# A change to a kernel

A Trainium2 kernel in raw Bass. Each change is traced through the code before it is run; then its result is given, and at the end why.

## The inputs

From the reference program:

~~~python
D_MODEL = 1024
BATCH = 1
SEQ = 512
DEPTH = 1
DEC_BATCH = 1
DEC_SEQ = 64
PAST_LEN = 256
EPS = 1e-6
F32 = jnp.float32
CHUNK = 64
N_PAST_CHUNKS = 8
BAND = (N_PAST_CHUNKS + 1) * CHUNK
WINDOW = N_PAST_CHUNKS * CHUNK
H_A = 8
DH_A = 64
WIDTH_A = H_A * DH_A
REL_CLIP = 128
H_B = 4
DK_B = 32
DV_B = 64
WIDTH_B = H_B * DV_B
GATE_RANK = 16
GATE_TAU = 16.0
H_C = 4
P_C = 64
WIDTH_C = H_C * P_C
N_GROUPS_C = 2
D_STATE = 64
CONV_W = 4
CONV_CH = WIDTH_C + 2 * N_GROUPS_C * D_STATE
D_MIX = WIDTH_A + WIDTH_B + WIDTH_C
IN_SPLIT = (WIDTH_A, WIDTH_A, WIDTH_A,
            H_B * DK_B, H_B * DK_B, WIDTH_B, GATE_RANK, WIDTH_B,
            WIDTH_C, CONV_CH, H_C)
IN_COLS = sum(IN_SPLIT)
N_EXPERT_GROUPS = 4
EXPERTS_PER_GROUP = 4
N_EXPERTS = N_EXPERT_GROUPS * EXPERTS_PER_GROUP
TOP_K_IN_GROUP = 2
D_EXPERT = 256
kernel_name = 'hybrid_streaming_encoder_step'
~~~

The reference program's inputs, by name, type and shape:

~~~text
x_prompt: float32 [1, 512, 1024]
x_sample: float32 [1, 64, 1024]
cache_k_a: float32 [1, 1, 256, 8, 64]
cache_v_a: float32 [1, 1, 256, 8, 64]
state_gla: float32 [1, 1, 4, 32, 64]
state_conv: float32 [1, 1, 3, 512]
state_ssm: float32 [1, 1, 4, 64, 64]
norm1_w: float32 [1, 1024]
w_in: float32 [1, 1024, 3092]
rel_bias_table: float32 [1, 8, 257]
gla_w_gate_up: float32 [1, 16, 128]
gla_b_gate: float32 [1, 128]
gla_norm_w: float32 [1, 64]
ssm_conv_w: float32 [1, 4, 512]
ssm_conv_b: float32 [1, 512]
ssm_dt_bias: float32 [1, 4]
ssm_a_log: float32 [1, 4]
ssm_d: float32 [1, 4]
ssm_norm_w: float32 [1, 256]
w_out: float32 [1, 1024, 1024]
norm2_w: float32 [1, 1024]
router_group_w: float32 [1, 1024, 4]
router_group_b: float32 [1, 4]
router_expert_w: float32 [1, 1024, 16]
router_expert_b: float32 [1, 16]
exp_w_gate: float32 [1, 16, 1024, 256]
exp_w_up: float32 [1, 16, 1024, 256]
exp_w_down: float32 [1, 16, 256, 1024]
final_norm_w: float32 [1024]
~~~

## The kernel

This version passes the check below. Parts that the changes do not touch are left out, as marked.

~~~python
from contextlib import ExitStack
import concourse.bass as bass
import numpy as np
from concourse import mybir
from concourse.alu_op_type import AluOpType as ALU
ACT = mybir.ActivationFunctionType
AX = mybir.AxisListType
F32 = mybir.dt.float32
I32 = mybir.dt.int32
U32 = mybir.dt.uint32
BF16 = mybir.dt.bfloat16
P = 128
def encoder_layer(nc, ins, outs):
# ... lines 14 to 17 left out
    D = x_prompt.shape[2]
    SEQ, DEC = x_prompt.shape[1], x_sample.shape[1]
    KD = D // P
    NT = SEQ // P + 1
    TOK = SEQ + DEC
    ROWS = [P] * (NT - 1) + [DEC]
    T0 = [P * i for i in range(NT)]
    HA, DH = cache_k.shape[3], cache_k.shape[4]
    WA = HA * DH
    PAST = cache_k.shape[2]
    HB, DK, DV = state_gla.shape[2:]
    HC, PC, NS = state_ssm.shape[2:]
    TAPS, CH = conv_w.shape[1:]
    NE, _, FE = exp_gate.shape[1:]
    NG = rg_w.shape[2]
    EG = NE // NG
    RANK = gate_up.shape[1]
# ... lines 35 to 37 left out
    CAP = 96
    ROUNDS = TOK // CAP
# ... lines 40 to 48 left out
    assert (D, SEQ, DEC, PAST, CLIP) == (1024, 512, 64, 256, 128) and WA == 512 and CH == 512
    C_Q, C_K, C_V = 0, WA, 2 * WA
    C_BQ = 3 * WA
    C_BK = C_BQ + HB * DK
    C_BV = C_BK + HB * DK
    C_LR = C_BV + HB * DV
    C_OG = C_LR + RANK
    C_Z = C_OG + HB * DV
    C_XBC = C_Z + HC * PC
    C_DT = C_XBC + CH
    COLS = C_DT + HC
    with ExitStack() as ctx:
        sems = {}
        def S(name):
            if name not in sems:
                sems[name] = ctx.enter_context(nc.semaphore(name))
            return sems[name]
        place = [0]
        def sb(name, shape, dt=F32, at=None):
            size = int(np.prod(shape[1:])) * mybir.dt.size(dt)
            size += (-size) % 32
            if at is None:
                at = place[0]
                place[0] += size
            return nc.alloc_sbuf_tensor_at(name, shape, dt, offset=base + at), at, at + size
        base = -(-nc.sbuf_base // 32) * 32
        SLOT_W = 532
        NSLOT = 3
        wring, _, _ = sb("weight_ring", [P, NSLOT, KD * SLOT_W])
        down, down_at, down_end = sb("down_ring", [P, 2, FE // P * D])
        ident, _, _ = sb("ident", [P, P])
        triu, _, _ = sb("triu", [P, P])
        striu, _, _ = sb("striu", [P, P])
        ones, _, _ = sb("ones", [P, P])
        par, _, _ = sb("params_T", [P, 64])
# ... lines 84 to 89 stand in the diff
        iot, _, e = sb("iota", [P, 2, P], I32, at=mixT_at + 4 * WA // P * TOK)
        lvf, _, e = sb("level_compare", [P, 3, P], at=e)
        prow, _, e = sb("params_rows", [64, P], at=e)
        assert e <= mixT_at + 4 * KD * TOK
        stage, stage_at, _ = sb("stage", [P, 2, D])
        mixer_at = place[0]
        kB, _, _ = sb("gla_kT", [P, TOK])
        qB, _, _ = sb("gla_qT", [P, TOK])
        bcum, _, _ = sb("gla_b", [P, TOK])
        wup, _, _ = sb("gla_w_up", [RANK, HB * DK])
        qbd, _, _ = sb("gla_q_blocks", [P, HB, P])
        qE, qE_at, e = sb("gla_q_decayed", [P, 2, HB, P // 2], at=place[0])
        qk, _, e = sb("gla_qk", [P, P], at=e)
        hsel, _, e = sb("gla_head_of_row", [P, HB], at=e)
        place[0] = qE_at + 8 * HB * P
        assert e <= place[0]
        kE, _, _ = sb("gla_k_decayed", [P, 2, P])
        dif, _, _ = sb("gla_exponents", [P, 2, P])
        att, _, _ = sb("gla_scores", [P, HB, P])
        qs, _, _ = sb("gla_q_from_start", [P, P])
        kd, _, _ = sb("gla_k_to_end", [P, P])
        kdn, _, _ = sb("gla_k_to_end_nat", [P, P])
        Sg, _, _ = sb("gla_state", [P, 2, HB, DV])
        bv, _, _ = sb("gla_v", [P, NT, HB * DV])
        ogz, _, _ = sb("gates", [P, NT, HB * DV + HC * PC])
        lmask, _, _ = sb("level_masks", [P, 8, P], mybir.dt.uint8)
        gv, _, _ = sb("gla_o", [P, HB * DV])
        gt, _, _ = sb("gla_o_tmp", [P, HB * DV])
        xpre, _, e = sb("conv_in", [P, CH // P, TOK + 6], at=down_at)
        ctmp, _, e = sb("conv_sum", [P, 2, TOK + 4], at=e + (-e) % 32)
        thx, _, e = sb("conv_tanh", [P, TOK + 4], at=e + (-e) % 32)
        assert e <= down_end
        h2T, h2T_at, e = sb("h2T", [P, 2, KD, P], at=down_at + 4 * (FE // P) * D)
        assert e <= down_end
        xnat, _, _ = sb("xB_nat", [P, 3 * P])
        dec, _, _ = sb("ssd_decay", [P, HC, P])
        cbm, _, _ = sb("ssd_cb", [P, 2, P])
        xdt, _, _ = sb("ssd_x_dt", [P, HC, PC])
        xw, _, _ = sb("ssd_x_w", [P, HC, PC])
        xD, _, _ = sb("ssd_x_skip", [P, HC, PC])
        hst, _, _ = sb("ssd_state", [P, 2, 2, PC])
        yv, _, _ = sb("ssd_y", [P, HC * PC])
        yt, _, _ = sb("ssd_tmp", [P, HC * PC])
        xc, xc_at, xc_end = sb("conv_out", [P, CH // P, TOK + 4])
        ckT, _, e = sb("att_cached_kT", [P, WA // P, PAST], at=xc_at)
        cv, _, e = sb("att_cached_v", [P, PAST // P, WA], at=e)
        assert e <= xc_end
        qT, qT_at, _ = sb("att_qT", [P, WA // P, TOK])
        kT, kT_at, kT_end = sb("att_kT", [P, WA // P, TOK])
        V, V_at, _ = sb("att_v", [P, NT, WA])
        gth, _, _ = sb("gates_tanh", [P, NT, 512], at=V_at)
        mixer_end = place[0]
        rtab, _, _ = sb("bias_table", [HA, 2 * CLIP + 1], at=qT_at)
        xrel, _, e = sb("bias_table_long", [HA, 384], at=qT_at + 1056)
        xlast, _, e = sb("x_last_tile", [P, D], at=e)
        assert e <= kT_at
        gtmp, _, e = sb("gla_tmp", [P, 2, TOK], at=kT_at)
        lrT, _, e = sb("gla_lowrank", [RANK, TOK], at=e)
        lrn, _, e = sb("gla_lowrank_nat", [P, NT, RANK], at=e)
        assert e <= kT_end
        knat, _, e = sb("att_k_nat", [P, NT, WA], at=hT_at)
        assert e <= hT_end
        bias, _, e = sb("att_bias", [P, HA, 2 * P], at=down_at)
        assert e <= down_at + 4 * (FE // P) * D
        x1, x1_at, e = sb("x1", [P, 2, D], at=mixer_at)
        w2b, _, e = sb("norm2_b", [P, D], at=e)
        Pm, _, e = sb("att_p", [P, 2, 512], at=e)
        PT, _, e = sb("att_pT", [P, 2, 512], at=e)
        ye, _, e2 = sb("expert_y", [P, YBUF, D], at=x1_at)
        assert e2 <= e
        h2, h2_at, e = sb("h2", [P, 2, D], at=e)
        sg, _, e2 = sb("expert_silu", [P, 2, FE], at=h2_at)
        hid, _, e2 = sb("expert_hidden", [P, 2, FE], at=e2)
        hidT, _, e2 = sb("expert_hiddenT", [P, 2, FE // P, P], at=e2)
        assert e2 <= e
        lgt, _, e = sb("router_logits", [P, NT, NG + NE], at=e)
        ones_b, _, e = sb("ones_bf16", [P, P], BF16, at=e)
        before_b, _, e = sb("earlier_bf16", [P, P], BF16, at=e)
        tokid, _, e = sb("token_parts", [P, NT, 3], BF16, at=e)
        trash, _, e = sb("trash_row", [P, OWN, 2], at=e)
        idw, _, e = sb("token_and_weight", [P, NT, 2, 2], I32, at=e)
        wq, _, e = sb("slot_weight", [P, PASSES, 2], I32, at=e)
        more_id, _, e = sb("more_token_and_weight", [P, 2], I32, at=e)
        picked, _, e = sb("picked", [P, NT, NE], BF16, at=e)
        place_e, _, e = sb("place_or_none", [P, NT, NE], at=e)
        idp, _, e = sb("token_sum", [P, 2, 2], at=e)
        rid, _, e = sb("rows_to_add", [P, PASSES + 1], I32, at=e)
        onehot, _, e = sb("slot_one_hot", [P, 2, NT, P], BF16, at=e)
        gu2, gu2_at, e = sb("gate_up_2", [P, 2 * KD * FE], at=e)
        assert e <= xc_at, (e, xc_at)
        xg, _, _ = sb("expert_x", [P, 2, D], at=h2T_at)
        xgT, _, e = sb("expert_xT", [P, 2, KD, P], at=xc_at)
        assert e <= xc_end
        gu1, _, e = sb("gate_up_1", [P, 2 * KD * FE], at=hT_at)
        assert e <= hT_end
        gu5, _, e = sb("gate_up_5", [P, 2 * KD * FE], at=mixT_at)
        assert e <= stage_at
        dn0, _, _ = sb("down_0", [P, FE // P * D], at=stage_at)
        dn2, _, _ = sb("down_2", [P, FE // P * D], at=qT_at)
        dn3, _, _ = sb("down_3", [P, FE // P * D], at=kT_at)
        dn4, _, _ = sb("down_4", [P, FE // P * D], at=V_at)
        rw, _, _ = sb("router_w", [P, KD, NG + NE])
        rb, _, _ = sb("router_b", [P, NG + NE])
        desc, _, _ = sb("router_order", [P, 4])
        ebase, _, _ = sb("expert_base", [P, NE])
        ri, _, _ = sb("router_index", [P, 64], I32)
        slot_i, _, _ = sb("slot_iota_i", [P, CAP], I32)
        slot_f, _, _ = sb("slot_iota", [P, CAP])
        zmap, _, _ = sb("empty_slots", [ROUNDS * NE, CAP, 2], I32)
        dtw, _, _ = sb("dt_work", [P, 10, NT * HC])
        rt, _, _ = sb("router", [P, 16, NT, NE])
        assert base + place[0] <= nc.sbuf_usable_end
        A_SSQ, A_MS, A_RS, A_MH = 0, 8, 16, 24
# ... lines 203 to 210 left out
        bank = [ctx.enter_context(nc.psum_tensor(f"bank{b}", [P, 512], F32)) for b in range(8)]
        relpos_d = nc.dram_tensor("relative_bias", [HA, 384], F32, kind="Internal").ap()
# ... lines 213 to 215 left out
        G1, G2, GCW, GCB, GBG, GGN, GSN, GCS = 0, 8, 16, 32, 36, 37, 38, 40
        NPAR = 52
# ... lines 218 to 225 left out
        def tile_x(i, lo=0, hi=None):
            hi = D if hi is None else hi
            return x_prompt[0, T0[i]:T0[i] + P, lo:hi] if i < NT - 1 else x_sample[0, :, lo:hi]
        def x_in(i):
            r = ROWS[i]
            if i < 2:
                return stage[0:r, i, :]
            if i < 4:
                return V[:, :, :].rearrange("p i c -> p (i c)")[0:r, (i - 2) * D:(i - 1) * D]
            return xlast[0:r, :]
        assert NT == 5
        groups = [(C_BQ, 512 + RANK), (C_XBC, CH), (C_OG, 512), (C_Q, WA), (C_K, WA), (C_V, WA)]
        G_B, G_XBC, G_OG, G_Q, G_K, G_V, G_WO0, G_WO1, G_EXP = range(9)
# ... lines 239 to 304 left out
        def nkeys(i):
            return T0[i] + P if i < NT - 1 else PAST + DEC
        def cols(i):
            c = T0[i] + (3 if i == NT - 1 else 0)
# ... lines 309 to 311 left out
        def full(eng, key):
            b, n, _ = fills[key]
            eng.wait_ge(S(f"bank{b}_full"), n)
            return bank[b]
        def filled(eng, key):
            full(eng, key)
        def drained(eng, key):
            b, _, n = fills[key]
            eng.wait_ge(S(f"bank{b}_free"), n)
        def free(ins, key):
            ins.then_inc(S(f"bank{fills[key][0]}_free"), 1)
        def values_done(eng, p):
            i, j = divmod(p, PAIRS)
            if j == PAIRS - 1:
                filled(eng, ("ao", i))
# ... lines 327 to 329 left out
        def _(pe):
            mm, tr = nc.tensor.matmul, nc.tensor.transpose
            def fill(key, b):
                if count[b] > 0:
                    pe.wait_ge(S(f"bank{b}_free"), count[b])
                count[b] += 1
                full_count[b] += 1
                fills[key] = (b, full_count[b], count[b])
                return bank[b]
            def done(ins, key):
                ins.then_inc(S(f"bank{fills[key][0]}_full"), 1)
            pe.wait_ge(S("consts"), 1)
# ... lines 342 to 362 stand in the diff
                return last
            def proj_nat(w, c0, n, i, b):
                for k in range(KD):
                    last = mm(bank[b][0:ROWS[i], 0:n], hT[:, k, T0[i]:T0[i] + ROWS[i]], w[:, k, c0:c0 + n],
                              start=(k == 0), stop=(k == KD - 1))
                return last
            def landed(g):
# ... lines 370 to 382 stand in the diff
                    for i in range(NT):
                        if i // (NT - 1) == n:
                            r = ROWS[i]
                            drained(pe, ("bv", i))
                            last = tr(o[0:RANK, T0[i] - n * SEQ:T0[i] - n * SEQ + r], lrn[0:r, i, :], ident[0:r, 0:r])
                    done(last, ("lr", n))
            def gla_gate_up():
# ... lines 390 to 392 left out
                for n, half in enumerate(HALVES):
                    o = fill(("gate", n), 2 + n)
                    done(mm(o[:, 0:HALF], wup[:, :], lrT[:, half], start=True, stop=True), ("gate", n))
            landed(G_XBC)
            w = ring(G_XBC, CH)
            for j in range(4):
                for n, half in enumerate(HALVES):
                    fill(("xbc", j, n), n)
                    done(proj_T(w, j * P, P, half, n), ("xbc", j, n))
# ... lines 402 to 406 left out
            def attention_projections():
# ... lines 408 to 412 left out
                landed(G_OG)
                w = ring(G_OG, 512)
                for i in range(NT):
                    o = fill(("ogz", i), turn_bank())
# ... lines 417 to 483 left out
            def conv_state():
                drained(pe, ("xbc", 3, 0))
                drained(pe, ("xbc", 3, 1))
# ... lines 487 to 537 left out
            def ssd(i):
# ... lines 539 to 552 left out
                rows = [slice(g * NS, (g + 1) * NS) for g in range(2)]
# ... lines 554 to 582 left out
            pe.wait_ge(S("zeroed"), 1)
            drained(pe, "s0T")
            drained(pe, ("bv", NT - 1))
            drained(pe, ("bv", NT - 2))
            drained(pe, ("bk", 0))
            drained(pe, ("bk", 1))
# ... lines 589 to 610 left out
            def scores(p):
# ... lines 612 to 618 left out
                rows = [slice(h * DH, (h + 1) * DH) for h in range(2)]
# ... lines 620 to 751 left out
            def expert_in(q):
                pe.wait_ge(S(f"xg{q % 2}_in"), 16 * (q // 2 + 1))
# ... lines 754 to 779 left out
            def expert_down(q):
                drained(pe, ("hT", q))
                both = experts_of(q)
                for e in (both[0], both[-1]):
                    s, n = down_home[e]
                    pe.wait_ge(S(f"down{s}_in"), 16 * n)
# ... lines 786 to 808 left out
            fullest = pe.value_load(ri[0:1, 60:61], min_val=0, max_val=TOK)
            for key in [("xgT", PASSES - 1, 0), ("xgT", PASSES - 1, 1), ("gu", PASSES - 2), ("hT", PASSES - 2),
                        ("hT", PASSES - 1), ("ye", PASSES - 1, 0), ("ye", PASSES - 1, 1)]:
                drained(pe, key)
            with pe.If(fullest > CAP):
                with pe.Fori(0, MORE) as t:
                    pe.wait_ge(S("more_x"), (t + 1) * 16)
                    for k in range(KD):
                        last = tr(bank[k // 4][:, k % 4 * CAP:(k % 4 + 1) * CAP], xg[0:CAP, 0, k * P:(k + 1) * P],
                                  ident[0:CAP, 0:CAP])
# ... lines 819 to 822 left out
                    for k in range(KD):
                        last = mm(bank[2][0:CAP, :], xgT[:, 0, k, 0:CAP], w[:, k], start=(k == 0), stop=(k == KD - 1))
                    last.then_inc(S("more_up"), 1)
                    pe.wait_ge(S("more_hidden"), t + 1)
                    for j in range(FE // P):
                        last = tr(bank[4][:, j * CAP:(j + 1) * CAP], hid[0:CAP, 0, j * P:(j + 1) * P], ident[0:CAP, 0:CAP])
                    last.then_inc(S("more_hidden_turned"), 1)
                    pe.wait_ge(S("more_hiddenT"), t + 1)
                    for hf in range(2):
                        for j in range(FE // P):
                            last = mm(bank[6 + hf][0:CAP, :], hidT[:, 0, j, 0:CAP],
                                      down[:, 0, j * D + hf * 512:j * D + (hf + 1) * 512],
                                      start=(j == 0), stop=(j == FE // P - 1))
                    last.then_inc(S("more_down"), 1)
            pe.nop()
        @block.sync
# ... lines 839 to 859 stand in the diff
            load(small[:, A_DTB:A_DTB + HC], bc(dt_bias, HC), "ssd_params_in")
            load(small[:, A_D:A_D + HC], bc(d_skip, HC), "ssd_params_in")
            load(wup[:, :], gate_up[0], "wup_in")
            for h in range(HC):
                at = (2 * (h % 2) + h // 2) * NS
                load(yt[0:PC, at:at + NS], state_ssm[0, 0, h], "state_in")
            for g in (1, 2):
                c, w = groups[g]
                load(ring(g, w), w_in[0, :, c:c + w].rearrange("(k p) c -> p k c", p=P), f"w{g}_in")
            sp.wait_ge(S("zeroed"), 1)
            for h in range(HB):
                load(Sg[h * DK:(h + 1) * DK, 1, h, :], state_gla[0, 0, h], "gla_state_in")
            load(map_d.rearrange("(p c) two -> p (c two)", p=ROUNDS * NE), zmap[:, :, :].rearrange("p c two -> p (c two)"),
                 "map_empty")
            load(h2_d[TOK:TOK + SPARE, :], x_prompt[0, 0:SPARE, :], "trash_in")
            load(x1_d[TOK:TOK + SPARE, :], x_prompt[0, 0:SPARE, :], "trash_in")
            load(rw[:, :, 0:NG], rg_w[0].rearrange("(k p) c -> p k c", p=P), "router_in")
            load(rw[:, :, NG:NG + NE], re_w[0].rearrange("(k p) c -> p k c", p=P), "router_in")
            load(rb[:, 0:NG], bc(rg_b, NG), "router_in")
# ... lines 879 to 885 stand in the diff
                src = (w_in[0, :, groups[g][0]:groups[g][0] + WA] if g <= G_V
                       else w_out[0, :, (g - G_WO0) * 512:(g - G_WO0 + 1) * 512])
                load(ring(g, 512), src.rearrange("(k p) c -> p k c", p=P), f"w{g % NSLOT}_in")
            drained(sp, ("goT", NT - 1))
            drained(sp, ("syT", NT - 1))
            drained(sp, ("stT", 1))
            sp.wait_ge(S("states_out"), 16 * (2 * HB + 4 + 2))
            for i in range(2):
                load(x1[0:ROWS[i], i, :], tile_x(i), f"x{i}_in")
            load(w2b[:, :], bc(norm2_w, D), "norm_rows_in")
            def load_gate_up(e):
                dst = gate_up_of(e)
                for half, part in ((slice(0, KD // 2), "early"), (slice(KD // 2, KD), "late")):
                    for u, src in ((0, exp_gate), (1, exp_up)):
                        load(dst[:, u, half], src[0, e].rearrange("(k p) f -> p k f", p=P)[:, half], arrival(e, part)[0])
            def load_down(e):
                s = down_home[e][0]
                load(DOWN[s].rearrange("p (j d) -> p j d", j=FE // P), exp_down[0, e].rearrange("(j p) d -> p j d", p=P),
                     f"down{s}_in")
            load_gate_up(LOADS[2])
            filled(sp, last_use[G_V])
# ... lines 907 to 919 left out
            filled(sp, last_use[G_WO1])
# ... lines 921 to 936 left out
            fullest = sp.value_load(ri[0:1, 60:61], min_val=0, max_val=TOK)
            drained(sp, ("ye", PASSES - 1, 1))
            with sp.If(fullest > CAP):
                with sp.Fori(0, MORE) as t:
                    dst = wring[:, 0, 0:2 * KD * FE].rearrange("p (u k f) -> p u k f", u=2, k=KD)
                    e = t % NE
                    for u, w in ((0, exp_gate), (1, exp_up)):
                        sp.dma_start(dst[:, u], w[0, bass.ds(e, 1)].rearrange("o (k p) f -> p (o k) f", p=P)
# ... lines 945 to 953 left out
            for i in range(NT):
                load(x_out(i), x1_d[T0[i]:T0[i] + ROWS[i], :], f"x{i}_in")
        @block.gpsimd
        def _(pool):
            chain = [0]
            def link(ins):
                chain[0] += 1
                ins.then_inc(S("pool_chain"), 1)
                pool.wait_ge(S("pool_chain"), chain[0])
            g = nc.gpsimd
            link(g.memset(ones[:, :], 1.0))
            link(g.affine_select(out=triu[:, :], in_=ones[:, :], pattern=[[1, P]], compare_op=ALU.is_ge, fill=0.0,
                                 base=0, channel_multiplier=-1))
            link(g.affine_select(out=striu[:, :], in_=ones[:, :], pattern=[[1, P]], compare_op=ALU.is_gt, fill=0.0,
                                 base=0, channel_multiplier=-1))
            g.tensor_tensor(ident[:, :], triu[:, :], striu[:, :], ALU.subtract).then_inc(S("consts"), 1)
# ... lines 970 to 997 stand in the diff
            filled(pool, ("cst", 1))
            pool.wait_ge(S("conv_out"), 4)
            src = bass.AP(tensor=relpos_d.tensor, offset=0, ap=[[1, P], [384, HA], [1, 2 * P]])
            g.dma_start(bias[:, :, :], src).then_inc(S("bias_in"), 16)
            for i in range(NT):
                r = ROWS[i]
                pool.wait_ge(S("q_blocks"), i + 1)
                for n, m in enumerate(levels(i)[:-1]):
                    c = n_lev[i] - i + n
                    pool.wait_ge(S("E"), c + 1)
                    if c >= 2:
                        filled(pool, lev_key[c - 2])
                    e_ = halves(dif[:, c % 2, 0:r], m)[:, :, 1, :]
                    g.tensor_tensor(qE[:, c % 2, :, 0:r // 2].rearrange("p h (n m) -> p h n m", m=m),
                                    later(qbd[:, :, 0:r], m), e_.unsqueeze(1).broadcast_to([P, HB, r // (2 * m), m]),
                                    ALU.mult).then_inc(S("q_decayed"), 1)
                if i:
                    filled(pool, ("lev", i - 1, len(levels(i - 1)) - 1))
                g.tensor_tensor(qk[:, 0:r], qB[:, T0[i]:T0[i] + r], kB[:, T0[i]:T0[i] + r], ALU.mult).then_inc(S("qk"), 1)
                drained(pool, ("xn", i))
                x = xnat[0:r, 0:2 * P].rearrange("p (h c) -> p h c", h=HC)
                def scaled(dst, col):
                    return g.tensor_tensor(dst[0:r, :, :], x,
                                           small[0:r, col:col + HC].unsqueeze(2).broadcast_to([r, HC, PC]), ALU.mult)
                if i:
                    filled(pool, ("ya", i - 1))
# ... lines 1024 to 1029 left out
                inv_rms(A_GS, A_GR, HB, r, "gla_mean", i + 1, "gla_rms")
                inv_rms(A_YS, A_YR, 2, r, "ssd_mean", i + 1, "ssd_rms")
            for i in range(NT):
                inv_rms(A_MS + i, A_RS + i, 1, ROWS[i], "norm2_mean", i + 1, "norm2_rms")
                if i + 2 < NT:
                    pool.wait_ge(S("h2"), i + 1)
                    pool.wait_ge(S(f"x1_out{i % 2}"), 16 * (i // 2 + 1))
                    g.dma_start(x1[0:ROWS[i + 2], i % 2, :], tile_x(i + 2)).then_inc(S(f"x1_tile{i + 2}_in"), 16)
# ... lines 1038 to 1043 left out
            def gather(q):
# ... lines 1045 to 1047 left out
                g.indirect_dma_start(out=xg[:, q % 2, :], out_offset=None, in_=h2_d,
                                     in_offset=bass.IndirectOffsetOnAxis(ap=ri[:, 16 + q:17 + q].bitcast(U32), axis=0),
                                     bounds_check=TOK - 1, oob_is_err=False).then_inc(S(f"xg{q % 2}_in"), 16)
# ... lines 1051 to 1083 left out
            fullest = pool.value_load(ri[0:1, 60:61], min_val=0, max_val=TOK)
            added(pool, PASSES + 1)
            with pool.If(fullest > CAP):
                with pool.Fori(0, MORE) as t:
                    g.dma_start(more_id[0:CAP, :], map_d[bass.ds((t % NE) * (TOK - CAP // NE) + t * (CAP // NE) + CAP, CAP), :]
# ... lines 1089 to 1103 left out
            for i in range(NT):
                inv_rms(A_MS + i, A_RS + i, 1, ROWS[i], "final_mean", i + 1, "final_rms")
        @block.scalar
        def _(act):
            a = nc.scalar.activation
            own = [0]
            def link(ins):
                own[0] += 1
                ins.then_inc(S("act_chain"), 1)
                act.wait_ge(S("act_chain"), own[0])
            def store(dst, src, sem):
                act.dma_start(dst, src).then_inc(S(sem), 16)
            def squares(i, rows, src, dump, sem):
# ... lines 1117 to 1132 stand in the diff
            free(a(hst[:, 1, :, :], bank[4][:, 0:2 * PC].rearrange("p (j c) -> p j c", j=2), ACT.Copy), "s0T")
# ... lines 1134 to 1146 stand in the diff
            act.wait_ge(S("dt_w"), 1)
            a(dtw[:, 4, :], dtw[:, 3, :], ACT.Ln).then_inc(S("dt_ln"), 1)
            drained(act, "par")
            a(xpre[:, :, SEQ + 3:SEQ + 6], par[:, GCS:GCS + 12].rearrange("p (t j) -> p j t", j=4),
              ACT.Copy).then_inc(S("conv_state_placed"), 1)
            moved = [0]
            def move(key):
                nm, n = key
                full(act, key)
# ... lines 1156 to 1160 left out
                if nm in ("q", "k"):
                    dst, sc = (qT, DH ** -0.5) if nm == "q" else (kT, 1.0)
                    free(a(dst[:, n // 2, HALVES[n % 2]], o[:, 0:HALF], ACT.Copy, scale=sc), key)
                    return
                if nm == "ckT":
                    free(a(ckT[:, :, n * P:(n + 1) * P], o[:, :].rearrange("p (j t) -> p j t", j=4), ACT.Copy), key)
                    return
                r = ROWS[n]
                if nm == "ogz":
                    free(a(ogz[0:r, n, :], o[0:r, :], ACT.Copy, scale=0.5), key)
                    drained(act, key)
                    a(gth[0:r, n, :], ogz[0:r, n, :], ACT.Tanh).then_inc(S("gates_tanh"), 1)
                    return
                at = slice(T0[n], T0[n] + r)
                if key == ("v", 0):
                    act.wait_ge(S("gates"), NT)
                if nm == "v":
                    dst = o_pv[0, 0, at] if n < NT - 1 else o_sv[0, 0]
                    src, sem = V[0:r, n, :], "v_out"
                else:
                    dst = o_pk[0, 0, at] if n < NT - 1 else o_sk[0, 0]
                    src, sem = knat[0:r, n, :], "k_out"
                free(a(src, o[0:r, :], ACT.Copy), key)
                drained(act, key)
                store(dst.rearrange("t h d -> t (h d)"), src, sem)
# ... lines 1186 to 1223 left out
            for i in range(NT):
# ... lines 1225 to 1236 left out
                a(kd[:, 0:r], bcum[:, t0:t1], ACT.Exp, scale=-1.0, bias=bcum[:, t1 - 1:t1]).then_inc(S("gla_exps"), 1)
                a(small[:, A_EBL:A_EBL + 1], bcum[:, t1 - 1:t1], ACT.Exp).then_inc(S("gla_exps"), 1)
# ... lines 1239 to 1275 left out
            for n in range(HEADS):
                p, second = divmod(n, 2)
                if not second and 1 <= p <= NT * PAIRS:
                    i, j = divmod(p - 1, PAIRS)
                    r, nk = ROWS[i], nkeys(i)
                    for h in range(2):
# ... lines 1282 to 1284 left out
                        src, nb, rest = bank[6 + h], nk // P, nk % P
# ... lines 1286 to 1320 left out
            for q in range(-1, PASSES + 1):
# ... lines 1322 to 1345 left out
                if q == 0:
                    act.wait_ge(S("map_written"), 16 * 2 * NT)
                    dst = wq[:, :, :].rearrange("p (g j) two -> p g j two", g=NG)
                    for j in range(OWN):
                        own = bass.AP(tensor=map_d.tensor, offset=2 * j * TOK, ap=[[2, CAP], [2 * EG * TOK, NG], [1, 2]])
                        act.dma_start(dst[0:CAP, :, j, :], own).then_inc(S("slot_weight_in"), 16)
                        shared = bass.AP(tensor=map_d.tensor, offset=2 * (OWN * TOK + j * SHARE),
                                         ap=[[2, SHARE], [2 * EG * TOK, NG], [1, 2]])
                        act.dma_start(dst[CAP:P, :, j, :], shared).then_inc(S("slot_weight_in"), 16)
# ... lines 1355 to 1357 left out
            with act.If(fullest > CAP):
                with act.Fori(0, MORE) as t:
                    act.wait_ge(S("more_turned"), t + 1)
                    a(xgT[:, 0, 0:4, 0:CAP], bank[0][:, 0:4 * CAP].rearrange("p (k c) -> p k c", k=4), ACT.Copy)
                    a(xgT[:, 0, 4:8, 0:CAP], bank[1][:, 0:4 * CAP].rearrange("p (k c) -> p k c", k=4), ACT.Copy).then_inc(S("more_xT"), 1)
# ... lines 1363 to 1365 left out
                    a(hidT[:, 0, :, 0:CAP], bank[4][:, 0:FE // P * CAP].rearrange("p (j c) -> p j c", j=FE // P),
                      ACT.Copy).then_inc(S("more_hiddenT"), 1)
                    act.wait_ge(S("more_down"), t + 1)
                    weight = more_id[0:CAP, 1:2].bitcast(F32)
                    a(ye[0:CAP, 0, 0:512], bank[6][0:CAP, :], ACT.Copy, scale=weight)
                    a(ye[0:CAP, 0, 512:1024], bank[7][0:CAP, :], ACT.Copy, scale=weight).then_inc(S("more_y"), 1)
            act.nop()
            for i in range(NT + 1):
                if i < NT:
                    r = ROWS[i]
                    act.wait_ge(S(f"x{i}_in"), 48 if i < 2 else 32)
                    squares(i, r, x_out(i).rearrange("p (a b) -> p a b", a=2), mixT[0:r, 0:2, 0:512], "final_sq")
                if i >= 1:
# ... lines 1379 to 1381 left out
                    dst = y_prompt[0, T0[n]:T0[n] + r, :] if n < NT - 1 else y_sample[0]
                    store(dst, x_out(n), "y_final")
# ... lines 1384 to 1388 left out
        def _(dve):
            v = nc.vector
            chain = [0]
            def link(ins):
                chain[0] += 1
                ins.then_inc(S("dve_chain"), 1)
                dve.wait_ge(S("dve_chain"), chain[0])
            def col(c, n=1, rows=P):
# ... lines 1397 to 1417 stand in the diff
            link(v.tensor_copy(lvf[:, 0, :], iot[:, 0, :]))
            link(v.tensor_tensor(lvf[:, 0, :], lvf[:, 0, :], striu[:, :], ALU.mult))
            for n, m in enumerate(LEV):
                link(v.tensor_scalar(lvf[:, 1 + n % 2, :], lvf[:, 0, :], float(m), None, ALU.is_ge))
                if n:
                    link(v.tensor_tensor(lmask[:, n, :], lvf[:, 1 + n % 2, :], lvf[:, 2 - n % 2, :], ALU.subtract))
                else:
                    link(v.tensor_copy(lmask[:, n, :], lvf[:, 1, :]))
            link(v.tensor_copy(lmask[:, 7, :], ident[:, :]))
            dve.wait_ge(S("zeroed"), 1)
            for h in range(HB):
                v.memset(hsel[h * DK:(h + 1) * DK, h:h + 1], 1.0)
            dve.wait_ge(S("table_in"), 16)
            link(v.tensor_copy(xrel[:, 0:2 * CLIP], rtab[:, 1:2 * CLIP + 1]))
            link(v.tensor_copy(xrel[:, 2 * CLIP:383], rtab[:, 2 * CLIP:2 * CLIP + 1].broadcast_to([HA, 127])))
# ... lines 1433 to 1436 left out
            link(v.tensor_scalar(par[:, GCW:GCW + 20], par[:, GCW:GCW + 20], 0.5, None, ALU.mult))
            for n, half in enumerate(HALVES):
                o = full(dve, ("bk", n))
                free(v.tensor_copy(kB[:, half], o[:, 0:HALF]), ("bk", n))
            drained(dve, ("bv", NT - 2))
            drained(dve, ("bv", NT - 1))
            dt_u = dtw[:, 0, :].rearrange("p (i h) -> p i h", i=NT)
            link(v.tensor_tensor(dt_u, dt_u, col(A_DTB, HC).unsqueeze(1).broadcast_to([P, NT, HC]), ALU.add))
            v.tensor_scalar(dtw[:, 8, :], dtw[:, 0, :], 0.0, None, ALU.max).then_inc(S("dt_u"), 1)
            dve.wait_ge(S("dt_e"), 1)
            v.tensor_scalar(dtw[:, 3, :], dtw[:, 2, :], 1.0, None, ALU.add).then_inc(S("dt_w"), 1)
            dve.wait_ge(S("dt_w"), 1)
            link(v.tensor_scalar(dtw[:, 5, :], dtw[:, 3, :], -1.0, None, ALU.add))
            link(v.tensor_scalar(dtw[:, 6, :], dtw[:, 5, :], 0.0, None, ALU.is_equal))
            link(v.tensor_tensor(dtw[:, 5, :], dtw[:, 5, :], dtw[:, 6, :], ALU.add))
            link(v.reciprocal(dtw[:, 7, :], dtw[:, 5, :]))
# ... lines 1453 to 1458 left out
            v.tensor_tensor(col(A_A, NT * HC).rearrange("p (i h) -> p i h", i=NT),
                            col(A_DT, NT * HC).rearrange("p (i h) -> p i h", i=NT),
                            col(A_NA, HC).unsqueeze(1).broadcast_to([P, NT, HC]), ALU.mult).then_inc(S("a_ready"), 1)
# ... lines 1462 to 1486 left out
            for j in range(4):
# ... lines 1488 to 1490 left out
                drained(dve, ("xbc", j, 0))
                drained(dve, ("xbc", j, 1))
# ... lines 1493 to 1512 left out
            for i in range(NT):
# ... lines 1514 to 1628 left out
                v.tensor_tensor(gv[0:r, :], gv[0:r, :], ogz[0:r, i, 0:HB * DV], ALU.mult).then_inc(S("gla_gated"), 1)
# ... lines 1630 to 1642 left out
            dve.wait_ge(S("zeroed"), 1)
# ... lines 1644 to 1758 left out
            v.tensor_tensor(picked[:, :, :], R(R_A1, NE), R(R_A2, NE), ALU.add).then_inc(S("picks"), 1)
# ... lines 1760 to 1779 left out
            def slot_tokens(q):
# ... lines 1781 to 1793 left out
                v.tensor_copy(shared, ri[CAP:P, 16 + q:17 + q]).then_inc(S("add_rows"), 1)
# ... lines 1795 to 1819 left out
            v.tensor_copy(ri[:, 60:61], col(A_MAX)).then_inc(S("max_count"), 1)
# ... lines 1821 to 1879 left out
    db, dec, _ = sh['x_sample']
    depth, _, _, ha, dh = sh['cache_k_a']
# ... lines 1882 to 1891 left out
~~~

## The check

Each version is built for the chip and then run in the instruction-level simulator with its race detector on. The run must end, and the outputs must be finite and agree with the reference within bounds. A version can fail by a data race, a semaphore race, a deadlock, NaN or inf, wrong values, a read of memory that it has not written, or a refusal by the build. The simulator fills memory that was never written with NaN and refuses most reads of bytes that still belong to an earlier tile. The race detector takes semaphore waits and drains, with what follows from them, as order. Queue order serves between TensorE's matmuls and transposes, except in the row-tile case below; on another engine it does not order a compute instruction's write after an earlier compute instruction's read, whatever the distance. It also counts as data races, when nothing orders them, two engines on one PSUM bank and 32-partition quadrant, reads included; two matmuls from different row tiles of one tiling mode into one bank and quadrant; and two Pool instructions in which different Q7 cores both read or both write the same 16 partitions, the cores being counted from each operand's start partition. A wait on an engine's compute instruction covers its earlier compute instructions. Most reads of SBUF or PSUM bytes last written under another tensor's name are refused, padding included.

## Change 1, to the kernel above

~~~diff
--- before.py
+++ after.py
@@ -84,6 +84,7 @@
         small, _, _ = sb("small", [P, 256])
         hT, hT_at, hT_end = sb("hT", [P, KD, TOK])
         mixT, mixT_at, e = sb("mixT", [P, KD, TOK])
+        diag, _, _ = sb("token_scale", [P, 2, P], at=mixT_at + 4 * (WA // P + 1) * TOK + 4096)
         cso, _, e = sb("conv_state_out", [4, 2, CH], at=mixT_at)
         sto, _, e = sb("ssd_state_out", [PC, 2, 2 * P], at=e)
         assert e <= mixT_at + 4 * WA // P * TOK
@@ -342,21 +343,18 @@
             pe.wait_ge(S("params_in"), 16 * 9)
             o = fill("par", 4)
             done(tr(o[:, 0:NPAR], prow[0:NPAR, :], ident[0:NPAR, 0:NPAR]), "par")
-            for i in range(NT):
-                r = ROWS[i]
-                pe.wait_ge(S("x_normed"), i + 1)
+            def turn_x(i):
+                r = ROWS[i]
+                pe.wait_ge(S("x_scale"), i + 1)
+                pe.wait_ge(S(f"x{i}_in"), 16)
                 for hf in range(2):
                     o = fill(("xT", i, hf), 2 + hf)
                     for k in range(4):
-                        last = tr(o[:, k * r:k * r + r], x_in(i)[:, (4 * hf + k) * P:(4 * hf + k + 1) * P], ident[0:r, 0:r])
+                        last = mm(o[:, k * r:k * r + r], x_in(i)[:, (4 * hf + k) * P:(4 * hf + k + 1) * P], diag[0:r, i % 2, 0:r],
+                                  start=True, stop=True)
                     done(last, ("xT", i, hf))
-            pe.wait_ge(S("state_in"), 16 * HC)
-            o = fill("s0T", 4)
-            for j in range(2):
-                last = tr(o[:, j * PC:(j + 1) * PC], yt[0:PC, j * P:(j + 1) * P], ident[0:PC, 0:PC])
-            done(last, "s0T")
-            drained(pe, ("xT", NT - 1, 0))
-            drained(pe, ("xT", NT - 1, 1))
+            turn_x(0)
+            turn_x(1)
             def proj_T(w, c0, m, half, b):
                 for k in range(KD):
                     last = mm(bank[b][0:m, 0:HALF], w[:, k, c0:c0 + m], hT[:, k, half], start=(k == 0), stop=(k == KD - 1))
@@ -370,13 +368,22 @@
                 pe.wait_ge(S(f"w{g % NSLOT}_in"), w_done(g))
             landed(G_B)
             w = ring(G_B, B_W)
+            for i in range(NT):
+                fill(("bv", i), i % 2)
+                drained(pe, ("xT", i, 0))
+                drained(pe, ("xT", i, 1))
+                done(proj_nat(w, 2 * P, HB * DV + RANK + HC, i, i % 2), ("bv", i))
+                if i + 2 < NT:
+                    turn_x(i + 2)
+            pe.wait_ge(S("state_in"), 16 * HC)
+            o = fill("s0T", 4)
+            for j in range(2):
+                last = tr(o[:, j * PC:(j + 1) * PC], yt[0:PC, j * P:(j + 1) * P], ident[0:PC, 0:PC])
+            done(last, "s0T")
             for j, nm in enumerate(("bq", "bk")):
                 for n, half in enumerate(HALVES):
                     fill((nm, n), 2 * j + n)
                     done(proj_T(w, j * P, P, half, 2 * j + n), (nm, n))
-            for i in range(NT):
-                fill(("bv", i), i % 2)
-                done(proj_nat(w, 2 * P, HB * DV + RANK + HC, i, i % 2), ("bv", i))
             def gla_gate():
                 for n in range(2):
                     o = fill(("lr", n), 2 + n)
@@ -839,21 +846,12 @@
         def _(sp):
             def load(dst, src, sem):
                 sp.dma_start(dst, src).then_inc(S(sem), 16)
-            rows = lambda a: a.rearrange("(k p) -> k p", p=P)
             load(x_in(0), tile_x(0), "x0_in")
-            load(prow[G1:G1 + 8, :], rows(norm1_w[0]), "params_in")
-            load(prow[G2:G2 + 8, :], rows(norm2_w[0]), "params_in")
-            load(prow[GCW:GCW + 16, :], conv_w[0].rearrange("t (j p) -> (t j) p", p=P), "params_in")
-            load(prow[GCB:GCB + 4, :], rows(conv_b[0]), "params_in")
-            load(prow[GBG:GBG + 1, :], rows(b_gate[0]), "params_in")
-            load(prow[GGN:GGN + 1, 0:DV], gla_norm_w, "params_in")
-            load(prow[GGN:GGN + 1, DV:2 * DV], gla_norm_w, "params_in")
-            load(prow[GSN:GSN + 2, :], rows(ssm_norm_w[0]), "params_in")
-            load(prow[GCS:GCS + 12, :], state_conv[0, 0].rearrange("t (j p) -> (t j) p", p=P), "params_in")
-            for i in range(1, NT):
-                load(x_in(i), tile_x(i), f"x{i}_in")
+            load(x_in(1), tile_x(1), "x1_in")
             for at, c, n in ((0, C_BQ, 512 + RANK), (512 + RANK, C_DT, HC)):
                 load(ring(G_B, B_W)[:, :, at:at + n], w_in[0, :, c:c + n].rearrange("(k p) c -> p k c", p=P), "w0_in")
+            for i in range(2, NT):
+                load(x_in(i), tile_x(i), f"x{i}_in")
             load(rtab[:, :], rel_table[0], "table_in")
             bc = lambda a, r: a.broadcast_to([P, r])
             load(small[:, A_AL:A_AL + HC], bc(a_log, HC), "ssd_params_in")
@@ -879,7 +877,7 @@
             load(rb[:, NG:NG + NE], bc(re_b, NE), "router_in")
             filled(sp, ("xT", NT - 1, 1))
             load(stage[:, :, 0:WA], cache_k[0, 0].rearrange("(c p) h d -> p c (h d)", p=P), "cached_k_in")
-            last_use = {G_B: ("bv", NT - 1), G_XBC: ("xbc", 3, 1), G_OG: ("ogz", NT - 1), G_Q: ("q", 7), G_K: ("k", 7),
+            last_use = {G_B: ("bk", 1), G_XBC: ("xbc", 3, 1), G_OG: ("ogz", NT - 1), G_Q: ("q", 7), G_K: ("k", 7),
                         G_V: ("v", NT - 1), G_WO0: ("wo", NT - 1, 0), G_WO1: ("wo", NT - 1, 1)}
             for g in (G_Q, G_K, G_V, G_WO0, G_WO1):
                 filled(sp, last_use[g - NSLOT])
@@ -970,28 +968,35 @@
             g.iota(iot[:, 0, :], pattern=[[0, P]], base=0, channel_multiplier=1)
             g.iota(iot[:, 1, :], pattern=[[1, P]], base=0, channel_multiplier=0).then_inc(S("iotas"), 1)
             g.memset(small[:, A_MH:A_MH + 20], -0.5).then_inc(S("half"), 1)
-            g.memset(qbd[:, :, :], 0.0)
-            g.memset(hsel[:, :], 0.0)
-            g.memset(att[:, :, :], 0.0)
-            g.memset(Sg[:, :, :, :], 0.0)
-            g.memset(hst[:, 0, :, :], 0.0)
-            g.memset(dtw[:, :, :], 0.0)
-            g.memset(xpre[:, :, 0:3], 0.0)
-            link(g.memset(zmap[:, :, :], 0))
-            g.iota(zmap[:, :, 0], pattern=[[1, CAP]], base=TOK, channel_multiplier=0)
-            g.iota(ri[:, 45:46], pattern=[[1, 1]], base=TOK, channel_multiplier=1)
-            g.iota(ri[:, 32:32 + NT], pattern=[[P, NT]], base=0, channel_multiplier=1)
-            g.iota(ri[:, 48:48 + NE], pattern=[[TOK, NE]], base=0, channel_multiplier=0)
-            g.iota(slot_i[:, :], pattern=[[1, CAP]], base=0, channel_multiplier=0)
-            g.iota(ri[:, 40:44], pattern=[[-1, 4]], base=4, channel_multiplier=0).then_inc(S("zeroed"), 1)
-            pool.wait_ge(S("zeroed"), 1)
             def inv_rms(col, out, n, rows, need, count, sem):
                 pool.wait_ge(S(need), count)
                 g.tensor_tensor(small[0:rows, out:out + n], small[0:rows, col:col + n],
                                 small[0:rows, A_MH:A_MH + n], ALU.pow).then_inc(S(sem), 1)
             pool.wait_ge(S("half"), 1)
             for i in range(NT):
-                inv_rms(A_MS + i, A_RS + i, 1, ROWS[i], "norm1_mean", i + 1, "norm1_rms")
+                r = ROWS[i]
+                inv_rms(A_MS + i, A_RS + i, 1, r, "norm1_mean", i + 1, "norm1_rms")
+                pool.wait_ge(S("norm1_rms"), i + 1)
+                if i >= 2:
+                    filled(pool, ("xT", i - 2, 1))
+                g.tensor_tensor(diag[0:r, i % 2, 0:r], ident[0:r, 0:r], small[0:r, A_RS + i:A_RS + i + 1].broadcast_to([r, r]),
+                                ALU.mult).then_inc(S("x_scale"), 1)
+                if i == 1:
+                    g.memset(qbd[:, :, :], 0.0)
+                    g.memset(hsel[:, :], 0.0)
+                    g.memset(att[:, :, :], 0.0)
+                    g.memset(Sg[:, :, :, :], 0.0)
+                    g.memset(hst[:, 0, :, :], 0.0)
+                    g.memset(dtw[:, :, :], 0.0)
+                    g.memset(xpre[:, :, 0:3], 0.0)
+                    link(g.memset(zmap[:, :, :], 0))
+                    g.iota(zmap[:, :, 0], pattern=[[1, CAP]], base=TOK, channel_multiplier=0)
+                    g.iota(ri[:, 45:46], pattern=[[1, 1]], base=TOK, channel_multiplier=1)
+                    g.iota(ri[:, 32:32 + NT], pattern=[[P, NT]], base=0, channel_multiplier=1)
+                    g.iota(ri[:, 48:48 + NE], pattern=[[TOK, NE]], base=0, channel_multiplier=0)
+                    g.iota(slot_i[:, :], pattern=[[1, CAP]], base=0, channel_multiplier=0)
+                    g.iota(ri[:, 40:44], pattern=[[-1, 4]], base=4, channel_multiplier=0).then_inc(S("zeroed"), 1)
+                    pool.wait_ge(S("zeroed"), 1)
             pool.wait_ge(S("rev_ready"), 1)
             g.dma_start(relpos_d[:, 0:383], xrel[:, 0:383]).then_inc(S("rev_out"), 16)
             pool.wait_ge(S("rev_out"), 16)
@@ -1117,16 +1122,31 @@
                 if i:
                     act.wait_ge(S(sem), i)
                 a(dump, src, ACT.Square, accum_out=small[0:rows, A_SSQ + i:A_SSQ + i + 1]).then_inc(S(sem), 1)
-            full(act, "par")
-            free(a(par[:, 0:NPAR], bank[4][:, 0:NPAR], ACT.Copy), "par")
-            for i in range(NT + 2):
-                if i < NT:
-                    act.wait_ge(S(f"x{i}_in"), 16)
-                    squares(i, ROWS[i], x_in(i).rearrange("p (a b) -> p a b", a=2), mixT[0:ROWS[i], 0:2, 0:512], "norm1_sq")
-                if i >= 2:
-                    j = i - 2
-                    act.wait_ge(S("norm1_rms"), j + 1)
-                    a(x_in(j), x_in(j), ACT.Copy, scale=small[0:ROWS[j], A_RS + j:A_RS + j + 1]).then_inc(S("x_normed"), 1)
+            def param(dst, src):
+                act.dma_start(dst, src).then_inc(S("params_in"), 16)
+            rows = lambda a: a.rearrange("(k p) -> k p", p=P)
+            param(prow[G1:G1 + 8, :], rows(norm1_w[0]))
+            param(prow[G2:G2 + 8, :], rows(norm2_w[0]))
+            param(prow[GCW:GCW + 16, :], conv_w[0].rearrange("t (j p) -> (t j) p", p=P))
+            param(prow[GCB:GCB + 4, :], rows(conv_b[0]))
+            param(prow[GBG:GBG + 1, :], rows(b_gate[0]))
+            param(prow[GGN:GGN + 1, 0:DV], gla_norm_w)
+            param(prow[GGN:GGN + 1, DV:2 * DV], gla_norm_w)
+            param(prow[GSN:GSN + 2, :], rows(ssm_norm_w[0]))
+            param(prow[GCS:GCS + 12, :], state_conv[0, 0].rearrange("t (j p) -> (t j) p", p=P))
+            for i in range(NT):
+                act.wait_ge(S(f"x{i}_in"), 16)
+                squares(i, ROWS[i], x_in(i).rearrange("p (a b) -> p a b", a=2), mixT[0:ROWS[i], 0:2, 0:512], "norm1_sq")
+                if i == 0:
+                    full(act, "par")
+                    free(a(par[:, 0:NPAR], bank[4][:, 0:NPAR], ACT.Copy), "par")
+            act.wait_ge(S("zeroed"), 1)
+            for i in range(NT):
+                r = ROWS[i]
+                o = full(act, ("bv", i))
+                a(dtw[0:r, 0, i * HC:(i + 1) * HC], o[0:r, HB * DV + RANK:HB * DV + RANK + HC], ACT.Copy)
+                a(lrn[0:r, i, :], o[0:r, HB * DV:HB * DV + RANK], ACT.Copy)
+                free(a(bv[0:r, i, :], o[0:r, 0:HB * DV], ACT.Copy), ("bv", i))
             act.wait_ge(S("ssd_params_in"), 48)
             a(small[:, A_NA:A_NA + HC], small[:, A_AL:A_AL + HC], ACT.Exp).then_inc(S("a_exp"), 1)
             full(act, "s0T")
@@ -1134,13 +1154,6 @@
             for n, half in enumerate(HALVES):
                 full(act, ("bq", n))
                 free(a(qB[:, half], bank[n][:, 0:HALF], ACT.Copy, scale=DK ** -0.5), ("bq", n))
-            act.wait_ge(S("zeroed"), 1)
-            for i in range(NT):
-                r = ROWS[i]
-                o = full(act, ("bv", i))
-                a(dtw[0:r, 0, i * HC:(i + 1) * HC], o[0:r, HB * DV + RANK:HB * DV + RANK + HC], ACT.Copy)
-                a(lrn[0:r, i, :], o[0:r, HB * DV:HB * DV + RANK], ACT.Copy)
-                free(a(bv[0:r, i, :], o[0:r, 0:HB * DV], ACT.Copy), ("bv", i))
             act.wait_ge(S("dt_u"), 1)
             link(a(dtw[:, 1, :], dtw[:, 0, :], ACT.Abs))
             a(dtw[:, 2, :], dtw[:, 1, :], ACT.Exp, scale=-1.0).then_inc(S("dt_e"), 1)
@@ -1397,21 +1410,25 @@
                 return small[0:rows, c:c + n]
             def mean(ssq, ms, n, rows, over, sem):
                 v.tensor_scalar(col(ms, n, rows), col(ssq, n, rows), 1.0 / over, EPS, ALU.mult, ALU.add).then_inc(S(sem), 1)
-            for n in range(NT + 2):
-                if n < NT:
-                    dve.wait_ge(S("norm1_sq"), n + 1)
-                    mean(A_SSQ + n, A_MS + n, 1, ROWS[n], D, "norm1_mean")
-                if n == 0:
-                    drained(dve, "par")
-                i = n - 2
-                if i >= 0:
-                    r = ROWS[i]
-                    for hf in range(2):
-                        o = full(dve, ("xT", i, hf))
-                        free(v.tensor_tensor(hT[:, 4 * hf:4 * hf + 4, T0[i]:T0[i] + r],
-                                             o[:, 0:4 * r].rearrange("p (k t) -> p k t", k=4),
-                                             par[:, G1 + 4 * hf:G1 + 4 * hf + 4].unsqueeze(2).broadcast_to([P, 4, r]),
-                                             ALU.mult), ("xT", i, hf))
+            def norm1_mean(n):
+                dve.wait_ge(S("norm1_sq"), n + 1)
+                mean(A_SSQ + n, A_MS + n, 1, ROWS[n], D, "norm1_mean")
+            def place_x(i):
+                r = ROWS[i]
+                for hf in range(2):
+                    o = full(dve, ("xT", i, hf))
+                    free(v.tensor_tensor(hT[:, 4 * hf:4 * hf + 4, T0[i]:T0[i] + r],
+                                         o[:, 0:4 * r].rearrange("p (k t) -> p k t", k=4),
+                                         par[:, G1 + 4 * hf:G1 + 4 * hf + 4].unsqueeze(2).broadcast_to([P, 4, r]),
+                                         ALU.mult), ("xT", i, hf))
+            norm1_mean(0)
+            norm1_mean(1)
+            drained(dve, "par")
+            place_x(0)
+            place_x(1)
+            for i in range(2, NT):
+                norm1_mean(i)
+                place_x(i)
             dve.wait_ge(S("iotas"), 1)
             dve.wait_ge(S("consts"), 1)
             link(v.tensor_tensor(iot[:, 0, :], iot[:, 0, :], iot[:, 1, :], ALU.bitwise_xor))
~~~

### Trace

1. Hunks in order.
- Allocation: new `diag`, [P, 2, P] fp32, inside `mixT`'s bytes.
- PE: the `x_normed` transposes become matmuls against `diag` in `turn_x`, waiting on `x_scale` and `x{i}_in`, banks 2/3; `s0T` (bank 4) moves down. The `bv` fills (banks 0/1) now come before `bq`/`bk`, interleaved with `turn_x(i + 2)`.
- SP: parameter loads leave, x1 goes first, x2 to x4 after the w0 loads; `last_use[G_B]` becomes `("bk", 1)`.
- Pool: zeroing moves to i == 1, and `diag` products with `x_scale` are added.
- ACT: issues the nine parameter DMAs, drops the scaling copy, moves `par` after the first square, moves the `bv` evacuation ahead of `s0T`.
- DVE: `norm1_mean` and `place_x` in a new order.

2. Does `diag` collide with a live neighbour? `mixT` takes 4·8·576 = 18432 bytes. `diag` starts at 4·5·576 + 4096 = 15616 and ends at 16640. `iota` covers 9216 to 10240, `level_compare` ends at 11776, `params_rows` ends at 12288. `cso` and `sto` end at 6144. The squares dump `mixT[0:r, 0:2, 0:512]` ends at (576+512)·4 = 4352. All are disjoint. Pool capacity does not change, because `at=` is given, and `e` is not overwritten by the new line.

3. When `mixT` proper is written over `diag` (row 6 columns 448 on, row 7 columns 0 to 127), are PE's reads finished? The mixer outputs placed there come from the `syT` fills, issued on PE after every `turn_x`, and a wait on those fills covers earlier PE instructions. The exact writer lines are left out; the printed order of keys gives no overlap in time.

4. Is the product right and legal? `mm(o[:, k*r:k*r+r], x[:, 128 columns], diag[0:r, i % 2, 0:r])` has stationary [r, 128], moving [r, r], output [128, r]. The result at (c, t) is x[t, c]·rs[t], the normalised transpose. Four outputs of 128 columns fill exactly 512 fp32, one bank. Each has `start=True`; the Trainium skill's PSUM page says this clears bits over the whole bank but not data, and no group accumulates across instructions, so the earlier quarters keep their values. For i = 4, r = 64: slot 0, rows and columns 0 to 63, outputs 256 columns wide. The older larger contents of slot 0 are not read.

5. Who writes `diag` first, and from what? Pool multiplies `ident` by `small[..A_RS + i]`. `ident` is written by Pool earlier with `consts`; Pool does not wait on `consts`, but `pool.wait_ge(S("half"), 1)` waits on a later Pool instruction, which covers it. `A_RS + i` is produced by `inv_rms` and followed by `pool.wait_ge(S("norm1_rms"), i + 1)`. Off-diagonals are 0 times a finite number. All operands are SBUF, start partition 0; the zero-step broadcast has the form used by `scaled`.

6. Slot reuse. At i = 2 Pool waits `filled(pool, ("xT", 0, 1))`, bank3_full ≥ 1; that PE instruction follows the bank 2 matmuls of tile 0, so all reads of slot 0 are done. At i = 3 it waits for bank3_full ≥ 2, at i = 4 for ≥ 3. The earlier Pool write is ordered through `x_scale` and PE. The later norm2 rewrite of `A_RS` follows the Pool read through the same chain and `norm2_mean`.

7. Could the interleave deadlock? PE: par needs `consts` and nine DMAs (144), issued by ACT before any ACT wait. The nine entries cover 8+8+16+4+1+1+2+12 = 52 rows, equal to `NPAR`. ACT does squares(0), then copies par, for which it needs only par's full from PE, so nothing circles. `turn_x(0)` needs x_scale 1, from norm1_mean(0), from squares(0). `turn_x(1)` needs x_scale 2; DVE does norm1_mean(1) before waiting for par or xT.
- i = 0: `bv` 0 in bank 0, no earlier fill; drains xT 0; `turn_x(2)` needs bank2_free ≥ 2 from `place_x(1)` and x_scale 3. DVE runs `place_x(1)` and then norm1_mean(2), both supplied already.
- i = 1: `turn_x(3)` needs norm1_mean(3), after `place_x(2)`, supplied by `turn_x(2)`.
- i = 2: `fill(("bv", 2), 0)` needs bank0_free ≥ 1. ACT frees it only after squares(4) and `zeroed`. Squares depend on x loads and their own semaphore; `zeroed` comes at Pool i == 1, after norm1_mean 2. Both are available. `turn_x(4)` then needs norm1_mean(4), after `place_x(3)`, already turned.
- i = 4: drains xT 4, bank free counts 5. It ends.

8. Bank counts after the reorder. Bank 0: bv0, bv2, bv4, bq0 give 1, 2, 3, 4. Bank 1: bv1, bv3, bq1 give 1, 2, 3. ACT evacuates bv 0 to 4, then s0T, then bq 0 and 1, the order in which PE fills. Banks 2/3 have five xT fills and then bk, drained by DVE. Each refill waits for all earlier frees, so no two engines meet on a bank. Bank 4 has par then s0T, both freed by ACT.

9. Does `hT` race, being read per tile while DVE writes the next? `proj_nat` reads columns T0[i] to T0[i]+r only, after both xT drains of i; `place_x(i+1)` writes other columns. `bq` and `bk` read halves after the loop drained all five tiles.

10. Does the earlier `bv` evacuation overwrite raw x still needed by `turn_x(4)`? Tiles 2 and 3 lie in `V`, tile 4 in `xlast`, asserted to end by `kT_at`. `lrn` is inside `kT`, `bv` and `dtw` are their own buffers. No overlap. `dtw` and the Pool memset are ordered by `act.wait_ge(S("zeroed"), 1)`.

11. Raw x reads by PE: `pe.wait_ge(S(f"x{i}_in"), 16)` is explicit. The `stage` overwrite by SP waits `("xT", NT - 1, 1)`, which covers PE's reads and, through `x_scale`, ACT's squares of 0 and 1. The second increments of `x0_in` and `x1_in` come after the mixer, so waits for 16 are unambiguous.

12. Ring slot 0: `w0` is last read by `bk` 1 now, and `last_use[G_B]` names it; bank3_full ≥ 6. The `bv` reads are earlier on PE. This closes the weight reload.

13. Moved zeroing: printed users of the zeroed buffers (SP's `Sg` load, ACT's `dtw`, DVE's `hsel`, PE later) each wait on `zeroed`. SP has already loaded x0 and x1 before that wait, so no cycle. `zmap`'s memset is still linked before its iota.

14. Removed names: `x_normed` has no printed waiter left; `rows` in SP has no printed use. The left-out lines could hold one, but none is shown.

15. Weighing: no printed line yields a race, a cycle or a wrong value. The riskiest new access is PE's read of the two-slot `diag` against Pool's rewrite, closed by `filled(pool, ("xT", i - 2, 1))`; next is reading `hT` by tile, closed by the two drains before `proj_nat`. The forecast is a pass, with the remaining doubt in unseen lines.

Verdict before the run: it passes the check (chance of passing: 88 in 100).

### Result

The version passed the check. It also gave the right result on a Trainium2 chip.

## Why change 1 passed

A near version failed with a data race:

~~~text
RaceCondition: Single-core race (core 0)
READ(weight_ring_49) without proper synchronization with prior op WRITE(weight_ring_49) that updates w0_in to 48, but this READ only waited on w0_in >= 32. The prior op is SDMA packets on HWDGE queue of SP (qSPDynamicHW) engines 0,1,2,3,4,5,6,7,8,9,10,11,12,13,14,15 (#30 on engine 0).
Prior Instruction I-2841 :  SP DMACopy wait:S[bank0_full]>=3 out=[dt.float32@weight_ring_49_set:[[12768, 128], [512, 8], [1, 512]]] in=[dt.float32@in_w_in_set:[[3092, 128], [395776, 8], [1, 512]]] queue=qSPDynamicHW mode=Copy oob_is_err=True cce_op=AluOpType.bypass single_packet=False ant_dge_precooked=True  update:S[w0_in]+=16
[cut]
~~~

From that version to this one (the hunks that bear on the fault; one other is left out):

~~~diff
--- before.py
+++ after.py
@@ -878,5 +878,5 @@
             filled(sp, ("xT", NT - 1, 1))
             load(stage[:, :, 0:WA], cache_k[0, 0].rearrange("(c p) h d -> p c (h d)", p=P), "cached_k_in")
-            last_use = {G_B: ("bv", NT - 1), G_XBC: ("xbc", 3, 1), G_OG: ("ogz", NT - 1), G_Q: ("q", 7), G_K: ("k", 7),
+            last_use = {G_B: ("bk", 1), G_XBC: ("xbc", 3, 1), G_OG: ("ogz", NT - 1), G_Q: ("q", 7), G_K: ("k", 7),
                         G_V: ("v", NT - 1), G_WO0: ("wo", NT - 1, 0), G_WO1: ("wo", NT - 1, 1)}
             for g in (G_Q, G_K, G_V, G_WO0, G_WO1):
~~~

The easiest place to break is weight ring slot 0. The change moves `bq` and `bk` after the five `bv` fills, so PE's last read of the G_B weights is now `("bk", 1)`. SP reloads the slot with G_Q after `filled(sp, last_use[g - NSLOT])`. Here `last_use` names `("bk", 1)`. That fill is in bank 3 after five `xT` fills, so SP waits for `bank3_full` ≥ 6, which covers all earlier PE reads.

The near version kept `G_B: ("bv", NT - 1)`. Bank 0 takes bv 0, 2 and 4, which gives exactly the message's `wait:S[bank0_full]>=3`. The DMA with 8 rows of 512 columns brings `w0_in` to 48 while a read had waited only for 32. The message does not name the reader; likely it is a `bq` or `bk` matmul. Before the change `bv` came last, so the old entry was right.

The deciding rule, from the message and the stated check: the overwrite must be ordered after the last read. The one hunk of the near diff that is left out is not shown, and is stated not to bear on the fault.

The new `diag` slots hold too: Pool waits on `("xT", i - 2, 1)` before each rewrite. Both the simulator and the chip ran this version correctly.

The trace in hindsight. Step 12 decided it: it names `bk` 1 as the last reader of slot 0 and counts `bank3_full` ≥ 6, which recounts as five `xT` fills plus one. The offsets in step 2 (15616 to 16640), the 52 parameter rows and the bank 0 and 1 counts in step 8 also recount correctly. Step 3 rested on left-out writers of `mixT`, and step 14 on unseen lines that might use removed names. The pass settles both doubts for this build and these inputs. Step 12 gave the ring one brief line, though the near run shows it was the fault closest at hand.

To carry over. When matmul groups that share a weight buffer are reordered, find the new last reader and check that the wait before the buffer's reload names that reader's fill.
